# A change to a kernel

A Trainium2 kernel in Tile. Each change is traced through the code before it is run; then its result is given, and at the end why.

## The inputs

From the reference program:

~~~python
D_MODEL = 1024
BATCH = 1
SEQ = 256
DEPTH = 2
HEAD_DIM = 64
BLOCK = 128
A_GROUPS = ((128, 1), (512, 4), (2048, 16))
A_HEADS = 12
A_W = A_HEADS * HEAD_DIM
B_Q_HEADS = 16
B_KV_HEADS = 2
B_WINDOW = 128
B_QW = B_Q_HEADS * HEAD_DIM
B_KVW = B_KV_HEADS * HEAD_DIM
C_HEADS = 8
C_KEY_DIM = 64
C_VAL_DIM = 128
C_CHUNK = 128
C_QK = C_HEADS * C_KEY_DIM
C_V = C_HEADS * C_VAL_DIM
N_BRANCH = 3
D_FF = 2816
ROPE_THETA = 10000.0
LN_EPS = 1e-5
ALPHA = (2.0 * DEPTH) ** 0.25
BETA = (8.0 * DEPTH) ** -0.25
IN_SPLITS = (A_W, A_W, A_W, A_W, A_W, A_W, A_W, A_W, A_W, B_QW, B_KVW, B_KVW, C_QK, C_QK, C_V, C_V, N_BRANCH * D_MODEL)
V_COLS = (2, 5, 8, 11, 14)
IN_COLS = sum(IN_SPLITS)
kernel_name = 'hybrid_dilated_swa_retention_macaron_deepnorm'
_drawn_inputs = setup_inputs
def setup_inputs(seed: int = 0) -> dict:
    key = jax.random.key(seed)
    ks = jax.random.split(key, 20)
    f32 = jnp.float32
    def nrm(k, shape, scale):
        return jax.random.normal(k, shape, f32) * scale
    x = jax.random.normal(ks[0], (BATCH, SEQ, D_MODEL), f32)
    offsets = jax.random.randint(ks[1], (BATCH, 1), 0, 4096, dtype=jnp.int32)
    positions = (jnp.arange(SEQ, dtype=jnp.int32)[None, :] + offsets).astype(jnp.int32)
    col_scale = jnp.concatenate([jnp.full((n,), BETA if i in V_COLS else 1.0, f32) for i, n in enumerate(IN_SPLITS)])
    w_in = nrm(ks[2], (DEPTH, D_MODEL, IN_COLS), D_MODEL ** -0.5) * col_scale
    gate_bias = nrm(ks[3], (DEPTH, N_BRANCH * D_MODEL), 0.02)
    attn_sinks = nrm(ks[4], (DEPTH, B_Q_HEADS), 0.5)
    w_proj_a = nrm(ks[5], (DEPTH, A_W, D_MODEL), BETA * A_W ** -0.5)
    w_proj_b = nrm(ks[6], (DEPTH, B_QW, D_MODEL), BETA * B_QW ** -0.5)
    w_proj_c = nrm(ks[7], (DEPTH, C_V, D_MODEL), BETA * C_V ** -0.5)
    w_out = nrm(ks[8], (DEPTH, D_MODEL, D_MODEL), BETA * D_MODEL ** -0.5)
    ffn1_up = nrm(ks[9], (DEPTH, D_MODEL, 2 * D_FF), D_MODEL ** -0.5)
    ffn1_down = nrm(ks[10], (DEPTH, D_FF, D_MODEL), BETA * D_FF ** -0.5)
    ffn2_up = nrm(ks[11], (DEPTH, D_MODEL, 2 * D_FF), D_MODEL ** -0.5)
    ffn2_down = nrm(ks[12], (DEPTH, D_FF, D_MODEL), BETA * D_FF ** -0.5)
    ln1_g = 1.0 + nrm(ks[13], (DEPTH, D_MODEL), 0.02)
    ln1_b = nrm(ks[14], (DEPTH, D_MODEL), 0.02)
    ln2_g = 1.0 + nrm(ks[15], (DEPTH, D_MODEL), 0.02)
    ln2_b = nrm(ks[16], (DEPTH, D_MODEL), 0.02)
    ln3_g = 1.0 + nrm(ks[17], (DEPTH, D_MODEL), 0.02)
    ln3_b = nrm(ks[18], (DEPTH, D_MODEL), 0.02)
    return {'x': x, 'positions': positions, 'w_in': w_in, 'gate_bias': gate_bias, 'attn_sinks': attn_sinks,
            'w_proj_a': w_proj_a, 'w_proj_b': w_proj_b, 'w_proj_c': w_proj_c, 'w_out': w_out,
            'ffn1_up': ffn1_up, 'ffn1_down': ffn1_down, 'ffn2_up': ffn2_up, 'ffn2_down': ffn2_down,
            'ln1_g': ln1_g, 'ln1_b': ln1_b, 'ln2_g': ln2_g, 'ln2_b': ln2_b, 'ln3_g': ln3_g, 'ln3_b': ln3_b}
def setup_inputs(seed=0):
    import zlib
    import numpy as np
    out = dict(_drawn_inputs(seed))
    spreads = {}
    factors = {'gate_bias': 64.0, 'attn_sinks': 25.19, 'w_proj_a': 4.295, 'w_proj_b': 4.003}
    for name, (base, spread) in spreads.items():
        noise = np.random.default_rng([zlib.crc32(name.encode()), seed]).standard_normal(out[name].shape)
        drawn = base * np.exp(spread * noise) if base else spread * noise
        out[name] = __import__('jax').numpy.asarray(drawn.astype(out[name].dtype))
    for name, factor in factors.items():
        out[name] = (out[name] * factor).astype(out[name].dtype)
    return out
~~~

## The kernel

This version passes the check below. Parts that the changes do not touch are left out, as marked.

~~~python
import math
from collections import deque
from contextlib import ExitStack
import numpy as np
import concourse.bass as bass
import concourse.tile as tile
from concourse import mybir
F32 = mybir.dt.float32
F32R = mybir.dt.float32r
BF16 = mybir.dt.bfloat16
I32 = mybir.dt.int32
AF = mybir.ActivationFunctionType
OP = mybir.AluOpType
PS = bass.MemoryType.PSUM
S, D, DEPTH, DFF = 256, 1024, 2, 2816
# ... lines 16 to 20 left out
OFF_QB = 9 * AW
OFF_KB = OFF_QB + 1024
OFF_CQ = OFF_KB + 256
OFF_CK = OFF_CQ + 512
# ... lines 25 to 32 stand in the diff
    return np.concatenate([np.arange(256 * j, 256 * j + 256), DFF + np.arange(256 * j, 256 * j + 256)])
def a_cols(part, s):
    return part * AW + 256 * s + np.arange(256)
def roped(cols):
    return cols.reshape(-1, 64)[:, HEAD_ORDER].reshape(-1)
def mixer_chunks():
    out = []
    for n in range(2):
        out.append(("cv", n, OFF_CV + 512 * n + np.arange(512)))
    out.append(("cq", 0, roped(OFF_CQ + np.arange(512))))
    out.append(("ck", 0, roped(OFF_CK + np.arange(512))))
# ... lines 44 to 58 stand in the diff
    return ([(0, r)] if r else []) + [(k, 4) for k in range(r, kt, 4)]
def plan():
    out = []
    std = lambda n: 512 * n + np.arange(512)
    def ffn(w):
        for j in range(11):
            out.append((w + "_up", "up", j, up_cols(j), 8))
        for n in range(2):
            out.append((w + "_down", "down", n, std(n), 22))
    ffn("ffn1")
    for kind, arg, cols in mixer_chunks():
        out.append(("w_in", kind, arg, cols, 8))
    gate = lambda b, n: out.append(("w_in", "gate", (b, n), OFF_G + 1024 * b + std(n), 8))
# ... lines 72 to 74 left out
    for n in range(2):
        gate(1, n)
    for b, w, kt in ((2, "w_proj_c", 8), (0, "w_proj_a", 6)):
        for n in range(2):
            gate(b, n)
            proj(b, n, w, kt)
    for n in range(2):
        out.append(("w_out", "out", n, std(n), 8))
    ffn("ffn2")
    return out
def unit_order():
    p = plan()
    units = [(c, k, n) for c, (_, _, _, _, kt) in enumerate(p) for k, n in k_groups(kt)]
# ... lines 88 to 97 stand in the diff
    h = np.arange(HC, dtype=f)
    lg = np.log1p(-np.exp2(f(-5.0) - h))
    i = np.arange(256, dtype=f)
    rel = i[None, :] - np.arange(128, dtype=f)[:, None]
    t = np.exp(lg[:, None, None] * np.maximum(rel, f(0.0)))
    t = np.where(rel >= 0, t, f(0.0)) * f(0.125)
    return np.ascontiguousarray(t.transpose(1, 0, 2)).astype(f)
class Kernel:
    PREP = 3
    STAGE = 3
    SLABS = 8
    def __init__(self, ctx, tc, a):
# ... lines 110 to 112 left out
        self.per = pool("per", bufs=1)
        self.wst = pool("wst", bufs=self.STAGE)
        self.whl = pool("whl", bufs=4)
        self.sml = pool("sml", bufs=4)
        self.acc = pool("acc", bufs=4, space=PS)
        self.pt = pool("pt", bufs=1, space=PS)
# ... lines 119 to 130 stand in the diff
        for g in gens:
            try:
                next(g)
                alive.append(g)
            except StopIteration:
                pass
        return alive
    def tick(self, half):
# ... lines 139 to 150 stand in the diff
    def busy(self):
        return self.waiting or self.fresh or self.pairs or self.tasks[0] or self.tasks[1]
    def drain(self):
        while self.busy():
            self.tick(0)
            self.tick(1)
    def build_units(self):
        self.chunks, self.units = [], []
        off = 0
        for l in range(DEPTH):
            p, us = unit_order()
            base = len(self.chunks)
            for c, (w, kind, arg, cols, kt) in enumerate(p):
# ... lines 164 to 168 left out
        for c, k, n, _ in self.units:
# ... lines 170 to 174 left out
    def dma_until(self, u):
        while self.dma_next <= min(u, len(self.units) - 1):
            _, _, n, off = self.units[self.dma_next]
            t = self.wst.tile([128, 4, 512], F32, name="ws")
# ... lines 179 to 183 left out
    def dma_early(self, v, k):
        _, _, n, off = self.units[v]
        if k == 0:
            self.staged[v] = self.wst.tile([128, 4, 512], F32, name="ws")
# ... lines 188 to 207 left out
    def lo_until(self, u):
        self.hi_until(u)
        while self.lo_next <= min(u, len(self.units) - 1):
# ... lines 211 to 214 left out
            self.nc.vector.tensor_tensor(wl[:, :n], ws[:, :n], wh[:, :n].bitcast(F32), op=OP.subtract)
            self.lo_next += 1
            self.dma_until(v + self.STAGE)
    def mm_unit(self, u, t, mid=None, tick=False):
        nc = self.nc
        c, k0, n, _ = self.units[u]
        ch = self.chunks[c]
        if ch["ps"][t] is None:
            ch["ps"][t] = self.acc.tile([128, 512], F32, name="acc")
# ... lines 224 to 235 stand in the diff
        for i, (c0, c1, f) in enumerate(parts):
            for k in range(n):
                if mid and k == n // 2:
                    mid()
                pairs = f(k0 + k, wh[:, k], wl[:, k])
                for j, (a, b) in enumerate(pairs):
                    first = k0 + k == 0 and i == 0 and j == 0
                    last = ch["left"][t] == 0 and k == n - 1 and j == 2
                    nc.tensor.matmul(ps[:, c0:c1], a, b, start=first, stop=last, skip_group_check=len(parts) > 1)
# ... lines 245 to 249 left out
    def parts(self, ch, t):
        kind = ch["kind"]
        def pairs(k):
            if kind == "down":
                return self.hT[0][:, k], self.hT[1][:, k]
            if kind in ("proj", "out"):
                hi, lo = (self.mT if kind == "out" else self.yT[ch["arg"][0]])[k // 4]
                return hi[:, k % 4], lo[:, k % 4]
            return self.xT[0][:, k], self.xT[1][:, k]
        def tokens(i, order, c0=0, c1=512):
            def f(k, wh, wl):
                h, l = (order(v, i) for v in pairs(k))
                return (l, wh[:, c0:c1]), (h, wl[:, c0:c1]), (h, wh[:, c0:c1])
            return f
        def channels(b):
            def f(k, wh, wl):
                h, l = pairs(k)
                c = slice(128 * b, 128 * b + 128)
# ... lines 268 to 281 stand in the diff
        self.ident = self.per.tile([128, 128], F32, name="ident")
        load = lambda t, n: nc.sync.dma_start(self.x[t][:, 512 * n:512 * n + 512],
                                              a["x"][128 * t:128 * t + 128, 512 * n:512 * n + 512])
        nc.scalar.dma_start(self.ident, a["ident"])
# ... lines 286 to 291 left out
        load(1, 1)
        for v in (1, 2):
            for k in range(4):
# ... lines 295 to 301 stand in the diff
        self.cos = self.per.tile([128, 256], F32, name="cos")
        self.sin = self.per.tile([128, 256], F32, name="sin")
        self.gbias = self.per.tile([128, DEPTH, 3, 8], F32, name="gbias")
        self.st = [self.per.tile([128, 2, 6], F32, name=f"st{t}") for t in range(2)]
    def warm_up(self, n):
        if n == 6:
            self.zero = self.fp.tile([128, 512], BF16, name="zero")
            self.nc.vector.memset(self.zero, 0.0)
            self.warm = self.p1.tile([128, 512], F32, name="S", bufs=2)
        for _ in range(n):
            self.nc.tensor.matmul(self.warm, self.zero[:, :128], self.zero, start=True, stop=True)
    def late_setup(self):
        nc, a, p = self.nc, self.a, self.fp
        sk, ps = a["attn_sinks"], a["pos"]
        pos = p.tile([128, 256], I32, name="pos")
        freq = p.tile([128, 2], F32, name="freq")
        for _ in range(4):
# ... lines 319 to 323 left out
        q.dma_start(self.sink, bass.AP(tensor=sk.tensor, offset=sk.offset, ap=[[0, 128], [HB, DEPTH], [1, HB]]))
        q.dma_start(self.mask, a["mask"])
        for _ in range(6):
# ... lines 327 to 345 left out
        nc.scalar.activation(self.sin, ang, AF.Sin, scale=freq[:, 1:2])
# ... lines 347 to 359 left out
        self.nc.vector.tensor_tensor(lo, ps, hi.bitcast(F32), op=OP.subtract)
    def x_transposes(self, t, js=(0, 1)):
        nc = self.nc
        for j in js:
# ... lines 364 to 368 left out
            sl = lambda v: v[:, 4 * j:4 * j + 4, 128 * t:128 * t + 128]
# ... lines 370 to 373 left out
        nc.vector.scalar_tensor_tensor(xs, xs, scale, ps, op0=OP.mult, op1=OP.add)
        nc.vector.bn_stats(self.st[t][:, n], xs)
    def norm(self, t, eps):
# ... lines 377 to 382 left out
        for n in range(2):
            sl = slice(512 * n, 512 * n + 512)
# ... lines 385 to 407 left out
        ps = self.pt.tile([128, 2, 256], F32, name="T")
# ... lines 409 to 418 left out
    def rope(self, dst, ps):
        nc = self.nc
        n = ps.shape[1]
        t1, t2 = (self.mp.tile([128, 2, 256], F32, name="rt", bufs=3)[:, :n] for _ in range(2))
        trig = lambda v: v[:, None, :].to_broadcast([128, n, 256])
        nc.vector.stream_shuffle(t2, ps, SWAP)
        nc.vector.tensor_tensor(t1, ps, trig(self.cos), op=OP.mult)
        nc.vector.tensor_tensor(t2, t2, trig(self.sin), op=OP.mult)
        dst(t1, t2)
    def roped(self, half, ps, slab, order="nat"):
        dst = slab[:, 2 * half:2 * half + 2]
        ps = ps.rearrange("p (b t) -> p b t", b=2)
        def add(t1, t2):
            if order == "nat":
# ... lines 433 to 491 stand in the diff
    def vb_task(self, vT):
        nc = self.nc
        ps = self.pt.tile([128, 2, 128], F32, name="T")
        for t in range(2):
# ... lines 496 to 691 stand in the diff
        self.roped(t, ps, self.cqk[0])
    def done_ck(self, ch, t, ps):
        if t == 0:
            self.cqk[1] = self.new_slab()
        self.roped(t, ps, self.cqk[1])
        if t == 1:
            for p in range(HC // 2):
                self.queue(self.c_pair(p), "two")
            self.dec = []
            for i in range(2):
                d = self.new_slab()
                self.nc.gpsimd.dma_start(d, self.a["decay"][:, 4 * i:4 * i + 4])
                self.dec.append(d)
    def done_cg(self, ch, t, ps):
        nc, n = self.nc, ch["arg"]
        assert self.c_done >= 4 * n + 4
        z = self.mp.tile([128, 512], F32, name="rt", bufs=3)
        nc.scalar.activation(z, ps, AF.Silu)
        y = self.y[2][:, t, 512 * n:512 * n + 512]
# ... lines 711 to 724 stand in the diff
        Sp = self.two_S()
        Q, K = ([x[64 * e:64 * e + 64, p] for e in range(2)] for x in self.cqk)
        for e in range(2):
# ... lines 728 to 749 stand in the diff
        nc.scalar.activation(r, U, AF.Copy)
        yield
        for i in range(4):
            nc.vector.bn_stats(st[:, i], r[:, i // 2, i % 2])
            nc.vector.bn_aggr(mv[:, i], st[:, i:i + 1])
        rs = self.sml.tile([128, 4], F32, name="crs", bufs=2)
        nc.vector.tensor_scalar(rs, mv[:, :, 1], EPS, None, op0=OP.add)
        nc.gpsimd.tensor_tensor(rs, rs, self.nhalf, op=OP.pow)
        yield
        for i in range(4):
            nc.vector.tensor_scalar(r[:, i // 2, i % 2], r[:, i // 2, i % 2], mv[:, i, 0:1], rs[:, i:i + 1],
                                    op0=OP.subtract, op1=OP.mult)
        self.c_done = 2 * p + 2
        yield
    def pair(self):
        return tuple(self.mp.tile([128, 4, 256], F32R, name="slab", bufs=self.SLABS) for _ in range(2))
    def queue_yT(self, br, nb):
        self.yT[br] = {}
        for half in range(2):
            self.tasks[half].append(self.yT_task(br, range(2 * half, nb, 4)))
    def yT_task(self, br, blocks):
        nc = self.nc
# ... lines 772 to 785 stand in the diff
    def done_gate(self, ch, t, ps):
        nc, (br, n) = self.nc, ch["arg"]
        g = self.mp.tile([128, 512], F32, name="rt", bufs=3)
        self.gate[n, t] = g
        for i in range(2):
            sl = slice(256 * i, 256 * i + 256)
            b = 4 * n + 2 * t + i
            nc.scalar.activation(g[:, sl], ps[:, sl], AF.Sigmoid, bias=self.gbias[:, ch["layer"], br, b:b + 1])
        if br == 1:
            m = self.m[:, 2 * n + t]
            nc.vector.tensor_tensor(m, m, g, op=OP.mult)
# ... lines 797 to 803 stand in the diff
            return
        g = self.gate[n, t]
        nc.vector.tensor_tensor(g, ps, g, op=OP.mult)
        nc.vector.tensor_tensor(m, m, g, op=OP.add)
        if br == 0:
            if t == 0:
                self.mT.append(self.pair())
            hi, lo = self.mT[n]
            self.split(hi[:, 2 * t:2 * t + 2], lo[:, 2 * t:2 * t + 2], m.rearrange("p (b t) -> p b t", b=2))
            if n == 1 and t == 1:
                self.load_gain(self.nc.gpsimd, 2, ch["layer"], [self.mp.tile([128, 1024], F32, name="slab", bufs=self.SLABS)
                                                for _ in range(2)])
    def done_out(self, ch, t, ps):
        n = ch["arg"]
# ... lines 818 to 820 left out
    def open_phase(self, kind, l):
        es = ExitStack()
        if kind == "ffn":
            self.fp = es.enter_context(self.tc.tile_pool(name="ffn", bufs=1, reuse_waits="tile"))
            self.hT = [self.fp.tile([128, 22, 256], F32R, name=f"hT{i}") for i in range(2)]
# ... lines 826 to 833 stand in the diff
        self.build_units()
        self.setup()
        W = 3
        which = {"ffn1": 1, "mix": 2, "ffn2": 3}
        phases = []
        for u, (c, _, _, _) in enumerate(self.units):
            ph = (self.chunks[c]["layer"], self.phase_name(c))
            if not phases or phases[-1][0] != ph:
                phases.append([ph, u, u])
            phases[-1][2] = u + 1
        for i, ((l, name), s, e) in enumerate(phases):
            es = self.open_phase("mix" if name == "mix" else "ffn", l)
            if i == 0:
                first = s + 1
# ... lines 848 to 858 left out
            else:
                first = s + W
# ... lines 861 to 875 left out
            self.drain()
# ... lines 877 to 888 left out
        for t in range(2):
            for n in range(2):
                sl = slice(512 * n, 512 * n + 512)
# ... lines 892 to 900 left out
def host_arrays(inputs):
# ... lines 902 to 904 left out
    for l in range(DEPTH):
        p, us = unit_order()
        mats = {g: get({"ffn1_up": "ffn1_up", "ffn1_down": "ffn1_down"}.get(g, g))[l] for g in {c[0] for c in p}}
        for c, k, n in us:
            g, _, _, cols, _ = p[c]
# ... lines 910 to 942 left out
~~~

## The check

Each version is built for the chip and then run in the instruction-level simulator with its race detector on. The run must end, and the outputs must be finite and agree with the reference within bounds. A version can fail by a data race, a semaphore race, a deadlock, NaN or inf, wrong values, a read of memory that it has not written, or a refusal by the build. The simulator fills memory that was never written with NaN and refuses most reads of bytes that still belong to an earlier tile. Tile gives a tile its slot at its first write; tiles of one tag take their slots in the order in which the code first writes them, while other ready work may be reordered; a deadlock over slots is found when the kernel is built. The race detector takes semaphore waits and drains, with what follows from them, as order. Queue order serves between TensorE's matmuls and transposes, except in the row-tile case below; on another engine it does not order a compute instruction's write after an earlier compute instruction's read, whatever the distance. It also counts as data races, when nothing orders them, two engines on one PSUM bank and 32-partition quadrant, reads included; two matmuls from different row tiles of one tiling mode into one bank and quadrant; and two Pool instructions in which different Q7 cores both read or both write the same 16 partitions, the cores being counted from each operand's start partition. A wait on an engine's compute instruction covers its earlier compute instructions. Most reads of SBUF or PSUM bytes last written under another tensor's name are refused, padding included.

## Change 1, to the kernel above

~~~diff
--- before.py
+++ after.py
@@ -25,8 +25,7 @@
 OFF_CV = OFF_CK + 512
 OFF_CG = OFF_CV + 1024
 OFF_G = OFF_CG + 1024
-PI_ORDER = np.concatenate([np.arange(0, S, 2), np.arange(1, S, 2)])
-NEAR_ORDER = np.concatenate([128 * t + np.arange(c, 128, 2) for t in range(2) for c in range(2)])
+NEAR_ORDER = np.concatenate([np.arange(r, 128, 4) for r in range(4)])
 HEAD_ORDER = np.array([16 * (n // 32) + n % 16 + 32 * (n % 32 // 16) for n in range(64)])
 SWAP = [i ^ 16 for i in range(32)]
 def up_cols(j):
@@ -44,15 +43,15 @@
     for n in range(2):
         out.append(("bq", n, roped(OFF_QB + 512 * n + np.arange(512))))
     aqk = lambda s, g: out.append(("aqk", (s, g), np.concatenate([roped(a_cols(3 * g, s)), roped(a_cols(3 * g + 1, s))])))
-    out.append(("bkv", 0, np.concatenate([roped(OFF_KB + np.arange(128)), OFF_KB + 128 + np.arange(128), a_cols(8, 0)])))
+    out.append(("bkv", 0, np.concatenate([roped(OFF_KB + np.arange(128)), OFF_KB + 128 + np.arange(128), a_cols(2, 0)])))
     for n in range(2):
         out.append(("cg", n, OFF_CG + 512 * n + np.arange(512)))
     for s in range(3):
         for g in range(3):
             aqk(s, g)
-        out.append(("av12", s, np.concatenate([a_cols(2, s), a_cols(5, s)])))
         if s == 1:
-            out.append(("av3", 1, np.concatenate([a_cols(8, 1), a_cols(8, 2)])))
+            out.append(("av0", 0, np.concatenate([a_cols(2, 1), a_cols(2, 2)])))
+        out.append(("avf", s, np.concatenate([a_cols(5, s), a_cols(8, s)])))
     return out
 def k_groups(kt):
     r = kt % 4
@@ -88,10 +87,10 @@
     return p, units
 def masks():
     i = np.arange(256)
-    near = 128 + NEAR_ORDER[:128, None] - i
-    far = PI_ORDER[:128, None] - PI_ORDER[:128]
+    near = 128 + NEAR_ORDER[:, None] - i
+    far = np.arange(128)[:, None] % 64 - i[:64]
     d = i[128:, None] - i
-    ok = [(near >= 0) & (near <= 128), (far >= 0) & (far % 4 == 0), (far >= 0) & (far % 16 == 0), (d >= 0) & (d <= 127)]
+    ok = [(near >= 0) & (near <= 128), far >= 0, (far >= 0) & (far % 4 == 0), (d >= 0) & (d <= 127)]
     return np.ascontiguousarray(np.where(np.concatenate(ok, axis=1), 0.0, NEG).astype(np.float32))
 def decay():
     f = np.float32
@@ -119,12 +118,11 @@
         self.p1 = pool("p1", bufs=1, space=PS)
         self.tasks, self.fresh = [[], []], []
         self.pairs = []
-        self.one = -2
         self.waiting = deque()
         self.now = 0
     def start(self, gen):
         self.fresh.append(gen)
-    def queue(self, gen, kind="one"):
+    def queue(self, gen, kind):
         self.waiting.append((self.now + 2, gen, kind))
     def step(self, gens):
         alive = []
@@ -139,12 +137,10 @@
         self.pairs = self.step(self.pairs)
         alive = self.step(self.tasks[half])
         kind = self.waiting and self.waiting[0][0] <= self.now and self.waiting[0][2]
-        if kind == "one" or kind and half == 1 and self.now >= self.one + 2:
+        if kind == "quad" and not self.pairs or kind and kind != "quad" and half == 1:
             g = self.waiting.popleft()[1]
             next(g)
-            (self.pairs if kind == "pair" else alive).append(g)
-            if kind == "one":
-                self.one = self.now
+            (alive if kind == "two" else self.pairs).append(g)
         self.tasks[half] = alive + self.fresh
         self.fresh = []
         self.now += 1
@@ -224,12 +220,13 @@
         ps = ch["ps"][t]
         wh, wl = self.ready[u]
         if k0 == 0 and t == 0:
-            if ch["kind"] == "av12" and ch["arg"] == 2:
+            if ch["kind"] == "avf" and ch["arg"] == 2:
+                assert self.b_done == 4
                 self.queue_yT(1, 8)
             elif ch["kind"] == "gate" and ch["arg"] == (2, 0):
-                self.drain()
                 self.queue_yT(2, 8)
             elif ch["kind"] == "gate" and ch["arg"] == (0, 0):
+                self.drain()
                 self.queue_yT(0, 6)
         ch["left"][t] -= 1
         parts = self.parts(ch, t)
@@ -268,14 +265,11 @@
                 return (wl[:, c], h), (wh[:, c], l), (wh[:, c], h)
             return f
         nat = lambda v, i: v[:, 128 * i:128 * i + 128]
-        par = lambda v, i: v.rearrange("p (a c) -> p c a", c=2)[:, i]
         if kind in ("cq", "ck", "bq", "aqk", "gate", "proj") or kind == "up" and ch["arg"] > 1 or kind == "bkv" and t == 0:
             return [(256 * b, 256 * b + 256, channels(2 * t + b)) for b in range(2)]
-        if kind == "av12":
-            return [(0, 256, tokens(t, nat, 0, 256)), (256, 512, tokens(t, par, 256, 512))]
         if kind == "bkv":
-            return [(256 * i, 256 * i + 256, tokens(i, par, 256)) for i in range(2)]
-        return [(0, 512, tokens(t, par if kind == "av3" else nat))]
+            return [(256 * i, 256 * i + 256, tokens(i, nat, 256)) for i in range(2)]
+        return [(0, 512, tokens(t, nat))]
     def setup(self):
         nc, a = self.nc, self.a
         self.x = [self.per.tile([128, 1024], F32, name=f"x{t}") for t in range(2)]
@@ -295,7 +289,7 @@
                 self.dma_early(v, k)
         self.dma_until(self.STAGE - 1)
         self.xT = [self.per.tile([128, 8, 256], F32R, name=f"xT{i}") for i in range(2)]
-        self.mask = self.per.tile([128, 768], F32, name="mask")
+        self.mask = self.per.tile([128, 640], F32, name="mask")
         self.sink = self.per.tile([128, DEPTH, HB], F32, name="sink")
         self.nhalf = self.per.tile([128, 4], F32, name="nhalf")
         nc.vector.memset(self.nhalf, -0.5)
@@ -433,59 +427,54 @@
                 self.nc.vector.tensor_tensor(dst, t1, t2, op=OP.add)
                 return
             for b in range(2):
-                if order == "par":
-                    v = lambda x: x[:, b].rearrange("p (a c) -> p c a", c=2)
-                    d = dst[:, b].rearrange("p (c a) -> p c a", c=2)
+                if order == "quad":
+                    v = lambda x: x[:, b].rearrange("p (a c) -> p c a", c=4)
+                    d = dst[:, b].rearrange("p (c a) -> p c a", c=4)
                 else:
-                    v = lambda x: x[:, b].rearrange("p (t a c) -> p t c a", t=2, c=2)
-                    d = dst[:, b].rearrange("p (t c a) -> p t c a", t=2, c=2)
+                    v = lambda x: x[:, b].rearrange("p (t a c) -> p t c a", t=2, c=4)
+                    d = dst[:, b].rearrange("p (t c a) -> p t c a", t=2, c=4)
                 self.nc.vector.tensor_tensor(d, v(t1), v(t2), op=OP.add)
         self.rope(add, ps)
-    def split_heads(self, r, hi, lo):
-        nc = self.nc
-        own = (slice(0, 64), slice(64, 128))
-        to = lambda e, i: (own[e] if i == 0 else own[1 - e],) if hi is lo else own
-        head = lambda v, p, e: v.rearrange("p (b e) t -> p e b t", e=2)[p, e]
-        for e in range(2):
-            for p in to(e, 0):
-                nc.scalar.activation(head(hi, p, e), r[own[e]], AF.Copy)
-        yield
-        for e in range(2):
-            for p in to(e, 1):
-                nc.vector.tensor_tensor(head(lo, p, e), r[own[e]], head(hi, own[e], e).bitcast(F32), op=OP.subtract)
-        yield
     def new_slab(self):
         return self.mp.tile([128, 4, 256], F32, name="slab", bufs=self.SLABS)
-    def new_y(self):
-        return self.mp.tile([128, 2, 1024], F32, name="y", bufs=3)
+    def new_y(self, form="p (t c) -> p t c", n=2):
+        d = dict(zip("bt" if n == 8 else "tc", (n, 2048 // n)))
+        return self.mp.tile([128, 2048], F32, name="y", bufs=3).rearrange(form, **d)
     def done_aqk(self, ch, t, ps):
         s, g = ch["arg"]
         if t == 0:
             self.aqk[s, g] = self.new_slab()
-        self.roped(t, ps, self.aqk[s, g], "par" if g else "nat" if t else "near")
-    def va(self, s):
-        if s not in self.av:
-            self.av[s] = self.mp.tile([128, 3, 2, 256], F32, name="va", bufs=2)
-        return self.av[s]
-    def done_av12(self, ch, t, ps):
-        s = ch["arg"]
-        self.nc.scalar.activation(self.va(s)[:, 0:2, t], ps.rearrange("p (g c) -> p g c", g=2), AF.Copy)
-        if t == 1 and s != 1:
-            self.queue_a(s)
-    def done_av3(self, ch, t, ps):
-        for s in (1, 2):
-            self.nc.scalar.activation(self.va(s)[:, 2, t], ps[:, 256 * s - 256:256 * s], AF.Copy)
+        self.roped(t, ps, self.aqk[s, g], "quad" if g else "nat" if t else "near")
+    def done_av0(self, ch, t, ps):
+        if t == 0:
+            self.vn = self.mp.tile([128, 2, 2, 256], F32, name="vn")
+        self.nc.scalar.activation(self.vn[:, :, t], ps.rearrange("p (s c) -> p s c", s=2), AF.Copy)
+    def done_avf(self, ch, t, ps):
+        nc, s = self.nc, ch["arg"]
+        if t == 0:
+            self.vf[s] = self.mp.tile([128, 4, 256], F32, name="va", bufs=2)
+            self.stage = self.new_slab().rearrange("p (t g) c -> p t g c", t=2)
+        nc.scalar.activation(self.stage[:, t], ps.rearrange("p (g c) -> p g c", g=2), AF.Copy)
+        for r in range(4):
+            for g in range(2):
+                p0 = 64 * g + 32 * t
+                nc.gpsimd.dma_start(self.vf[s][p0:p0 + 32, r], self.stage[r::4, t, g])
         if t == 1:
-            self.queue_a(1)
+            self.queue(self.a_quad(s), "quad")
     def done_bkv(self, ch, t, ps):
         nc = self.nc
         if t == 1:
-            self.y[0] = self.new_y()
-            nc.scalar.activation(self.y[0][:, :, 768:], ps.rearrange("p (t c) -> p t c", t=2), AF.Copy)
+            self.y[0] = self.new_y("p (b t) -> p b t", 8)
+            nc.scalar.activation(self.y[0][:, 6:8], ps.rearrange("p (t c) -> p t c", t=2), AF.Copy)
             return
-        self.kb = tuple(self.mp.tile([128, 2, 256], F32R, name=f"kb{i}") for i in range(2))
-        self.vb = self.mp.tile([128, 2, 128], F32, name="vb", bufs=1)
-        self.rope_split(ps[:, None, :256], *self.kb)
+        self.kb = self.mp.tile([128, 2, 256], F32, name="kb")
+        self.vb = self.mp.tile([128, 2, 128], F32, name="vb")
+        def add(t1, t2):
+            for n in range(2):
+                r = slice(64 * n, 64 * n + 64)
+                for e in range(2):
+                    nc.vector.tensor_tensor(self.kb[64 * e:64 * e + 64, n], t1[r, 0], t2[r, 0], op=OP.add)
+        self.rope(add, ps[:, None, :256])
         vT = self.mp.tile([128, 512], F32, name="rt", bufs=3)
         nc.scalar.activation(vT[:, :256], ps[:, 256:], AF.Copy)
         self.start(self.vb_task(vT))
@@ -496,196 +485,195 @@
             nc.tensor.transpose(ps[:, t], vT[:, 128 * t:128 * t + 128], self.ident)
         nc.scalar.activation(self.vb, ps, AF.Copy)
         yield
-    def queue_a(self, s):
-        for item in (self.near_pair, self.far_pair):
-            for b in range(2):
-                self.queue(item(s, b), "pair")
-    def at(self):
-        return self.mp.tile([128, 512], F32, name="at", bufs=4)
-    def transpose_p(self, P, n):
-        nc = self.nc
-        ps = self.pt.tile([128, 512], F32, name="T")
-        for i in range(n):
-            nc.tensor.transpose(ps[:, 128 * i:128 * i + 128], P[:, 128 * i:128 * i + 128], self.ident)
-        nc.scalar.activation(P[:, :128 * n], ps[:, :128 * n], AF.Copy)
-    def softmax(self, P, Sp, cols, masks, nm, den):
-        nc = self.nc
-        mx = self.sml.tile([128, 2], F32, name="mx")
-        for t in range(2):
-            nc.vector.tensor_tensor_reduce(out=P[:, cols[t]], in0=Sp[:, cols[t]], in1=masks[t], op0=OP.add, op1=OP.max,
-                                           scale=1.0, scalar=-3e38, accum_out=mx[:, t:t + 1])
-        nc.vector.tensor_scalar(nm, mx, -0.125, None, op0=OP.mult)
-        for t in range(2):
-            nc.scalar.activation(P[:, cols[t]], P[:, cols[t]], AF.Exp, bias=nm[:, t:t + 1], scale=0.125, accum_out=den[:, t:t + 1])
+    def probs(self):
+        i = self.n_probs % 3
+        self.n_probs += 1
+        p = self.far_probs() if i == 2 else self.mp.tile([128, 768], F32, name="an", bufs=2)
+        return p[:, :768].rearrange("p (e k) -> p e k", e=2)
+    def far_probs(self):
+        return self.mp.tile([128, 1024], F32, name="af")
     def two_S(self):
         return [self.p1.tile([128, 512], F32, name="S", bufs=2) for _ in range(2)]
-    def near_pair(self, s, b):
-        nc = self.nc
-        if b == 0:
-            self.a_near[s] = self.sml.tile([128, 2, 2, 4], F32, name="near", bufs=2)
-            self.a_stat[s] = self.sml.tile([128, 2, 2, 2, 4], F32, name="stat", bufs=2)
-        near, stat = self.a_near[s], self.a_stat[s]
-        own = (slice(0, 64), slice(64, 128))
-        k = self.aqk[s, 0]
+    def transpose_p(self, P, lo, hi, spare=False):
+        nc = self.nc
+        ps = self.p1.tile([128, 512], F32, name="S", bufs=2) if spare else self.pt.tile([128, 512], F32, name="T")
+        for i in range(lo, hi):
+            nc.tensor.transpose(ps[:, 128 * (i - lo):128 * (i - lo) + 128], P[:, 128 * i:128 * i + 128], self.ident)
+        nc.scalar.activation(P[:, 128 * lo:128 * hi], ps[:, :128 * (hi - lo)], AF.Copy)
+    def pair_scores(self, q, k):
         Sp = self.two_S()
         for t in range(2):
-            for e, r in enumerate(own):
-                nc.tensor.matmul(Sp[e][:, 128 * t:128 + 256 * t], k[r, b, 128 * t:128 * t + 128],
-                                 k[r, 2 + b, :128 * t + 128], start=True, stop=True)
-        P = []
+            for e in range(2):
+                r = slice(64 * e, 64 * e + 64)
+                self.nc.tensor.matmul(Sp[e][:, 128 * t:128 + 256 * t], q[r, 128 * t:128 * t + 128],
+                                      k[r, :128 * t + 128], start=True, stop=True)
+        return Sp
+    def masked(self, P, Sp, mask, mx):
+        self.nc.vector.tensor_tensor_reduce(out=P, in0=Sp, in1=mask, op0=OP.add, op1=OP.max, scale=1.0, scalar=-3e38,
+                                            accum_out=mx)
+    def exp(self, P, nm, den):
+        self.nc.scalar.activation(P, P, AF.Exp, bias=nm, scale=0.125, accum_out=den)
+    TILES = (slice(0, 128), slice(128, 384))
+    def near_scores(self, s, b, stat):
+        nc = self.nc
+        k = self.aqk[s, 0]
+        Sp = self.pair_scores(k[:, b], k[:, 2 + b])
+        P = self.probs()
+        mx = self.sml.tile([128, 2, 2], F32, name="mx")
         for e in range(2):
-            P.append(self.at())
-            h = 2 * b + e
-            self.softmax(P[e], Sp[e], (slice(0, 128), slice(128, 384)), (self.mask[:, 128:256], self.mask[:, 0:256]),
-                         near[:, 0, :, h], near[:, 1, :, h])
-        yield
-        yield
-        self.transpose_p(P[0], 3)
-        yield
-        self.transpose_p(P[1], 3)
-        if b == 1:
             for t in range(2):
-                for c in range(2):
-                    nc.vector.tensor_copy(stat[own[t], :, 0, c], near[own[c], :, t])
-        yield
-        if b == 0:
-            self.a_u[s] = self.p1.tile([128, 2, 4, 64], F32, name="U")
-        U = self.a_u[s]
-        for e in range(2):
-            h = 2 * b + e
-            v = self.av[s][:, 0, :, 64 * h:64 * h + 64]
-            nc.tensor.matmul(U[:, 0, h], P[e][:, 0:128], v[:, 0], start=True, stop=True)
-            nc.tensor.matmul(U[:, 1, h], P[e][:, 128:256], v[:, 0], start=True, stop=False)
-            nc.tensor.matmul(U[:, 1, h], P[e][:, 256:384], v[:, 1], start=False, stop=True)
-            if h == 3:
-                for t in range(2):
-                    for c in range(2):
-                        nc.scalar.activation(self.y[0][own[t], c, 256 * s:256 * s + 256].rearrange("p (h d) -> p h d", d=64),
-                                             U[own[c], t], AF.Copy)
-        yield
-    def far_pair(self, s, b):
-        nc = self.nc
-        stat = self.a_stat[s]
-        own = (slice(0, 64), slice(64, 128))
-        Sp = self.two_S()
-        for t in range(2):
-            tq = slice(128 * t, 128 * t + 128)
-            for g in (1, 2):
-                k = self.aqk[s, g]
-                for e, r in enumerate(own):
-                    nc.tensor.matmul(Sp[e][:, 256 * t + 128 * g - 128:256 * t + 128 * g], k[r, b, tq], k[r, 2 + b, tq],
-                                     start=True, stop=True)
-        P = []
-        for e in range(2):
-            P.append(self.at())
-            h = 2 * b + e
-            self.softmax(P[e], Sp[e], (slice(0, 256), slice(256, 512)), (self.mask[:, 256:512],) * 2,
-                         stat[:, 0, 1, :, h], stat[:, 1, 1, :, h])
-        yield
-        yield
-        self.transpose_p(P[0], 4)
-        yield
-        self.transpose_p(P[1], 4)
-        if b == 1:
-            top = self.sml.tile([128, 2, 4], F32, name="top", bufs=2)
-            f = self.a_f = self.sml.tile([128, 2, 2, 4], F32, name="f", bufs=2)
-            w = self.sml.tile([128, 2, 2, 4], F32, name="w", bufs=2)
-            nc.vector.tensor_tensor(top, stat[:, 0, 0], stat[:, 0, 1], op=OP.min)
-            for g in range(2):
-                nc.vector.tensor_tensor(f[:, g], top, stat[:, 0, g], op=OP.subtract)
-            nc.scalar.activation(f, f, AF.Exp)
-            nc.vector.tensor_tensor(w, f, stat[:, 1], op=OP.mult)
-            nc.vector.tensor_tensor(top, w[:, 0], w[:, 1], op=OP.add)
-            nc.vector.reciprocal(top, top)
-            for g in range(2):
-                nc.vector.tensor_tensor(f[:, g], f[:, g], top, op=OP.mult)
-        yield
-        if b == 0:
-            self.a_u[s] = self.p1.tile([128, 2, 4, 64], F32, name="U")
-        U = self.a_u[s]
+                self.masked(P[:, e, self.TILES[t]], Sp[e][:, self.TILES[t]], self.mask[:, 128 - 128 * t:256], mx[:, t, e:e + 1])
+        nc.vector.tensor_scalar(stat[:, 0, :, 2 * b:2 * b + 2], mx, -0.125, None, op0=OP.mult)
         for e in range(2):
             h = 2 * b + e
             for t in range(2):
-                for g in (1, 2):
-                    if s == 0 and g == 2:
-                        v = self.y[0][:, t, 768 + 64 * h:832 + 64 * h]
-                    else:
-                        v = self.av[s][:, g, t, 64 * h:64 * h + 64]
-                    i = 2 * t + g - 1
-                    nc.tensor.matmul(U[:, t, h], P[e][:, 128 * i:128 * i + 128], v, start=g == 1, stop=g == 2)
-            if h == 3:
-                z = self.mp.tile([128, 512], F32, name="rt", bufs=3)
+                self.exp(P[:, e, self.TILES[t]], stat[:, 0, t, h:h + 1], stat[:, 1, t, h:h + 1])
+        return P
+    def far_scores(self, s, stat):
+        nc = self.nc
+        Sp = self.two_S()
+        for b in range(2):
+            for rp in range(2):
+                for g in range(2):
+                    k = self.aqk[s, g + 1]
+                    c0 = 256 * b + 128 * rp + 64 * g
+                    for e in range(2):
+                        for c in range(2):
+                            r = slice(64 * e, 64 * e + 64)
+                            tq = slice(64 * (2 * rp + c), 64 * (2 * rp + c) + 64)
+                            nc.tensor.matmul(Sp[e][64 * c:64 * c + 64, c0:c0 + 64], k[r, b, tq], k[r, 2 + b, tq],
+                                             start=True, stop=True)
+        P = self.far_probs()
+        mx = self.sml.tile([128, 2, 4], F32, name="fx")
+        for b in range(2):
+            for e in range(2):
+                h = 2 * b + e
+                for rp in range(2):
+                    c0 = 256 * b + 128 * rp
+                    self.masked(P[:, 256 * h + 128 * rp:256 * h + 128 * rp + 128], Sp[e][:, c0:c0 + 128],
+                                self.mask[:, 256:384], mx[:, rp, h:h + 1])
+        nc.vector.tensor_scalar(stat[:, 0], mx, -0.125, None, op0=OP.mult)
+        for h in range(4):
+            for rp in range(2):
+                self.exp(P[:, 256 * h + 128 * rp:256 * h + 128 * rp + 128], stat[:, 0, rp, h:h + 1], stat[:, 1, rp, h:h + 1])
+        return P
+    def a_quad(self, s):
+        nc = self.nc
+        new = lambda n: self.sml.tile([128, 2, 2, 4], F32, name=n, bufs=2)
+        near, far, moved, f, w = (new(n) for n in ("near", "far", "moved", "af", "aw"))
+        places = [(slice(32 * r, 32 * r + 32), t, slice(64 * (r % 2) + 32 * t, 64 * (r % 2) + 32 * t + 32), r // 2)
+                  for r in range(4) for t in range(2)]
+        P = []
+        for b in range(2):
+            P.append(self.near_scores(s, b, near))
+            yield
+            yield
+        F = self.far_scores(s, far)
+        yield
+        for rows, t, to, rp in places:
+            nc.vector.tensor_copy(moved[to, :, rp], near[rows, :, t])
+        top = self.sml.tile([128, 2, 4], F32, name="top", bufs=2)
+        nc.vector.tensor_tensor(top, moved[:, 0], far[:, 0], op=OP.min)
+        for g, x in enumerate((moved, far)):
+            nc.vector.tensor_tensor(f[:, g], top, x[:, 0], op=OP.subtract)
+        nc.scalar.activation(f, f, AF.Exp)
+        for g, x in enumerate((moved, far)):
+            nc.vector.tensor_tensor(w[:, g], f[:, g], x[:, 1], op=OP.mult)
+        nc.vector.tensor_tensor(top, w[:, 0], w[:, 1], op=OP.add)
+        nc.vector.reciprocal(top, top)
+        for g in range(2):
+            nc.vector.tensor_tensor(f[:, g], f[:, g], top, op=OP.mult)
+        fn = self.sml.tile([128, 2, 4], F32, name="fn", bufs=2)
+        for rows, t, to, rp in places:
+            nc.vector.tensor_copy(fn[rows, t], f[to, 0, rp])
+        yield
+        for b in range(2):
+            for e in range(2):
                 for t in range(2):
-                    v = lambda x: x.rearrange("p (h d) -> p h d", d=64)
-                    y = v(self.y[0][:, t, 256 * s:256 * s + 256])
-                    bc = lambda g: self.a_f[:, g, t, :, None].to_broadcast([128, 4, 64])
-                    zt = v(z[:, 256 * t:256 * t + 256])
-                    nc.vector.tensor_tensor(zt, U[:, t], bc(1), op=OP.mult)
-                    nc.vector.tensor_tensor(y, y, bc(0), op=OP.mult)
-                    nc.vector.tensor_tensor(y, y, zt, op=OP.add)
-        yield
+                    sl = P[b][:, e, self.TILES[t]]
+                    nc.vector.tensor_scalar(sl, sl, fn[:, t, 2 * b + e:2 * b + e + 1], None, op0=OP.mult)
+        for h in range(4):
+            for rp in range(2):
+                sl = F[:, 256 * h + 128 * rp:256 * h + 128 * rp + 128]
+                nc.vector.tensor_scalar(sl, sl, f[:, 1, rp, h:h + 1], None, op0=OP.mult)
+        yield
+        for x, n in ((P[0], 6), (P[1], 6), (F, 8)):
+            x = x.rearrange("p e k -> p (e k)") if n == 6 else x
+            self.transpose_p(x, 0, 4)
+            self.transpose_p(x, 4, n, spare=True)
+            yield
+        yield
+        self.a_values(s, P, F)
+    def a_values(self, s, P, F):
+        nc = self.nc
+        U = self.p1.tile([128, 2, 256], F32, name="U")
+        near = self.y[0][:, 6:8] if s == 0 else self.vn[:, s - 1]
+        mm = lambda out, v, p, first, last: nc.tensor.matmul(out, v, p, start=first, stop=last, skip_group_check=True)
+        for b in range(2):
+            head = lambda e: (U[64 * e:64 * e + 64, b], slice(64 * (2 * b + e), 64 * (2 * b + e) + 64), P[b][:, e],
+                              F[:, 256 * (2 * b + e):256 * (2 * b + e) + 256])
+            for e in range(2):
+                u, v, p, _ = head(e)
+                mm(u.rearrange("p (r t a) -> p t r a", r=4, t=2), near[:, 0, v], p[:, 0:256], True, False)
+            for e in range(2):
+                u, v, p, _ = head(e)
+                mm(u.rearrange("p (r t a) -> p t r a", r=4, t=2)[:, 1], near[:, 1, v], p[:, 256:384], False, False)
+            for r in range(4):
+                for e in range(2):
+                    u, v, _, p = head(e)
+                    mm(u[:, 64 * r:64 * r + 64], self.vf[s][:, r, v], p[:, 64 * r:64 * r + 64], False, r == 3)
+        nc.scalar.activation(self.y[0][:, 2 * s:2 * s + 2].rearrange("p b (a r) -> p b r a", r=4),
+                             U.rearrange("p b (r a) -> p b r a", r=4), AF.Copy)
     def done_bq(self, ch, t, ps):
         n = ch["arg"]
         if t == 0:
-            self.bq[n] = self.pair()
+            self.bq[n] = self.new_slab()
             if n == 0:
-                self.y[1] = self.new_y()
-        q = self.bq[n][t]
-        self.rope_split(ps.rearrange("p (b t) -> p b t", b=2), q, q)
-    def rope_split(self, ps, hi, lo):
-        def add(t1, t2):
-            self.nc.vector.tensor_tensor(t1, t1, t2, op=OP.add)
-            gen = self.split_heads(t1, hi, lo)
-            next(gen)
-            self.start(gen)
-        self.rope(add, ps)
-    def b_item(self, n, h):
+                self.y[1] = self.new_y("p (b t) -> p b t", 8)
+        self.roped(t, ps, self.bq[n])
+    def b_pair(self, n, b):
         nc, l = self.nc, self.layer
-        q = h // 4
-        if h % 4 == 0:
-            self.b_den[n, q] = self.sml.tile([128, 2, 4], F32, name="bden", bufs=2)
-            self.b_es[n, q] = self.sml.tile([128, 2, 4], F32, name="bes", bufs=2)
-        den, es = self.b_den[n, q], self.b_es[n, q]
-        Q = self.bq[n][h // 4][:, h % 4]
-        Sp = self.p1.tile([128, 512], F32, name="S", bufs=2)
-        cols = (slice(0, 128), slice(128, 384))
-        for t in range(2):
-            for i in (1, 0):
-                nc.tensor.matmul(Sp[:, cols[t]], Q[:, 128 * t:128 * t + 128], self.kb[i][:, n, :128 * t + 128],
-                                 start=i == 1, stop=i == 0)
-        P = self.at()
-        mx = self.sml.tile([128, 2], F32, name="bmx")
-        mask = (self.mask[:, 640:768], self.mask[:, 512:768])
-        for t in range(2):
-            nc.vector.tensor_tensor_reduce(out=P[:, cols[t]], in0=Sp[:, cols[t]],
-                                           in1=mask[t], op0=OP.add, op1=OP.max, scale=1.0, scalar=-3e38, accum_out=mx[:, t:t + 1])
-        sk = self.sink[:, l, 8 * n + h:8 * n + h + 1]
-        nc.vector.tensor_scalar(mx, mx, 0.125, sk, op0=OP.mult, op1=OP.max)
-        nm = self.sml.tile([128, 2], F32, name="bnm")
+        Sp = self.pair_scores(self.bq[n][:, b], self.kb[:, n])
+        P = self.b_p[n, b] = self.probs()
+        mx, nm, den, es = (self.sml.tile([128, 2, 2], F32, name=x) for x in ("bmx", "bnm", "bden", "bes"))
+        h = 8 * n + 2 * b
+        for e in range(2):
+            sk = self.sink[:, l, h + e:h + e + 1]
+            for t in range(2):
+                self.masked(P[:, e, self.TILES[t]], Sp[e][:, self.TILES[t]], self.mask[:, 512 - 128 * t:640], mx[:, e, t:t + 1])
+            nc.vector.tensor_scalar(mx[:, e], mx[:, e], 0.125, sk, op0=OP.mult, op1=OP.max)
         nc.vector.tensor_scalar(nm, mx, -1.0, None, op0=OP.mult)
-        for t in range(2):
-            nc.scalar.activation(P[:, cols[t]], P[:, cols[t]], AF.Exp, bias=nm[:, t:t + 1], scale=0.125,
-                                 accum_out=den[:, t, h % 4:h % 4 + 1])
-        nc.scalar.activation(es[:, :, h % 4], mx, AF.Exp, bias=sk, scale=-1.0)
-        yield
-        self.transpose_p(P, 3)
-        yield
-        if h % 4 == 0:
-            self.b_u[n, q] = self.p1.tile([128, 2, 4, 64], F32, name="U")
-        U = self.b_u[n, q]
+        for e in range(2):
+            sk = self.sink[:, l, h + e:h + e + 1]
+            for t in range(2):
+                self.exp(P[:, e, self.TILES[t]], nm[:, e, t:t + 1], den[:, e, t:t + 1])
+            nc.scalar.activation(es[:, e], mx[:, e], AF.Exp, bias=sk, scale=-1.0)
+        yield
+        nc.vector.tensor_tensor(den, den, es, op=OP.add)
+        nc.vector.reciprocal(den, den)
+        for e in range(2):
+            for t in range(2):
+                sl = P[:, e, self.TILES[t]]
+                nc.vector.tensor_scalar(sl, sl, den[:, e, t:t + 1], None, op0=OP.mult)
+        yield
+        x = P.rearrange("p e k -> p (e k)")
+        self.transpose_p(x, 0, 4)
+        yield
+        self.transpose_p(x, 4, 6)
+        if b % 2 == 0:
+            return
+        yield
+        U = self.p1.tile([128, 2, 256], F32, name="U")
         v = self.vb[:, :, 64 * n:64 * n + 64]
-        nc.tensor.matmul(U[:, 0, h % 4], P[:, 0:128], v[:, 0], start=True, stop=True)
-        nc.tensor.matmul(U[:, 1, h % 4], P[:, 128:256], v[:, 0], start=True, stop=False)
-        nc.tensor.matmul(U[:, 1, h % 4], P[:, 256:384], v[:, 1], start=False, stop=True)
-        if h % 4 == 3:
-            nc.vector.tensor_tensor(den, den, es, op=OP.add)
-            rd = self.sml.tile([128, 2, 4], F32, name="brd", bufs=2)
-            nc.vector.reciprocal(rd, den)
-            for t in range(2):
-                c0 = 512 * n + 256 * q
-                nc.vector.tensor_tensor(self.y[1][:, t, c0:c0 + 256].rearrange("p (h d) -> p h d", d=64),
-                                        U[:, t], rd[:, t, :, None].to_broadcast([128, 4, 64]), op=OP.mult)
-        yield
+        for i in range(2):
+            p = self.b_p[n, b - 1 + i]
+            for j in range(2):
+                for e in range(2):
+                    u = U[64 * e:64 * e + 64, i]
+                    nc.tensor.matmul(u[:, 128 * j:], v[:, j], p[:, e, 256 * j:256 + 128 * j], start=j == 0, stop=j == 1,
+                                     skip_group_check=True)
+        nc.scalar.activation(self.y[1][:, 4 * n + b - 1:4 * n + b + 1], U, AF.Copy)
+        self.b_done += 1
     def done_cq(self, ch, t, ps):
         if t == 0:
             self.cqk = [self.new_slab(), None]
@@ -711,14 +699,14 @@
         nc.vector.tensor_tensor(y, y, z, op=OP.mult)
         if n == 1 and t == 1:
             for i in range(2):
-                for h in range(8):
-                    self.queue(self.b_item(i, h))
+                for b in range(4):
+                    self.queue(self.b_pair(i, b), "pair")
     def done_cv(self, ch, t, ps):
         n = ch["arg"]
         if n == 0 and t == 0:
             self.y[2] = self.new_y()
         if t == 0:
-            self.cv[n] = self.mp.tile([128, 2, 512], F32, name="va", bufs=2)
+            self.cv[n] = self.mp.tile([128, 4, 256], F32, name="va", bufs=2).rearrange("p (t a) c -> p t (a c)", t=2)
         self.nc.scalar.activation(self.cv[n][:, t], ps, AF.Copy)
     def c_pair(self, p):
         nc = self.nc
@@ -728,22 +716,21 @@
             nc.tensor.matmul(Sp[e][:, 0:256], K[e][:, 0:128], Q[e], start=True, stop=True)
         for e in range(2):
             nc.tensor.matmul(Sp[e][:, 256:384], K[e][:, 128:256], Q[e][:, 128:256], start=True, stop=True)
-        A = []
+        A = self.probs()
         for e in range(2):
             h = 2 * p + e
-            A.append(self.at())
             dec = self.dec[h // 4][:, h % 4]
-            nc.vector.tensor_tensor(A[e][:, 0:256], Sp[e][:, 0:256], dec, op=OP.mult)
-            nc.vector.tensor_tensor(A[e][:, 256:384], Sp[e][:, 256:384], dec[:, 0:128], op=OP.mult)
+            nc.vector.tensor_tensor(A[:, e, 0:256], Sp[e][:, 0:256], dec, op=OP.mult)
+            nc.vector.tensor_tensor(A[:, e, 256:384], Sp[e][:, 256:384], dec[:, 0:128], op=OP.mult)
         yield
         yield
         U = self.p1.tile([128, 2, 2, 128], F32, name="U")
         for e in range(2):
             h = 2 * p + e
             v = self.cv[h // 4][:, :, 128 * (h % 4):128 * (h % 4) + 128]
-            nc.tensor.matmul(U[:, 0, e], A[e][:, 0:128], v[:, 0], start=True, stop=True)
-            nc.tensor.matmul(U[:, 1, e], A[e][:, 128:256], v[:, 0], start=True, stop=False)
-            nc.tensor.matmul(U[:, 1, e], A[e][:, 256:384], v[:, 1], start=False, stop=True)
+            nc.tensor.matmul(U[:, 0, e], A[:, e, 0:128], v[:, 0], start=True, stop=True)
+            nc.tensor.matmul(U[:, 1, e], A[:, e, 128:256], v[:, 0], start=True, stop=False)
+            nc.tensor.matmul(U[:, 1, e], A[:, e, 256:384], v[:, 1], start=False, stop=True)
         st = self.sml.tile([128, 4, 6], F32, name="cst", bufs=2)
         mv = self.sml.tile([128, 4, 2], F32, name="cmv", bufs=2)
         r = self.y[2].rearrange("p t (h d) -> p t h d", d=128)[:, :, 2 * p:2 * p + 2]
@@ -772,14 +759,14 @@
         for b in blocks:
             if b // 4 not in self.yT[br]:
                 self.yT[br][b // 4] = self.pair()
-            ps = self.pt.tile([128, 2, 256], F32, name="T")
-            for i in range(2):
-                for t in range(2):
-                    if br == 0:
-                        dst = ps[:, i].rearrange("p (a c) -> p c a", c=2)[:, t]
-                    else:
-                        dst = ps[:, i, 128 * t:128 * t + 128]
-                    nc.tensor.transpose(dst, self.y[br][:, t, 128 * (b + i):128 * (b + i) + 128], self.ident)
+            if br == 2:
+                ps = self.pt.tile([128, 2, 256], F32, name="T")
+                for i in range(2):
+                    for t in range(2):
+                        nc.tensor.transpose(ps[:, i, 128 * t:128 * t + 128],
+                                            self.y[br][:, t, 128 * (b + i):128 * (b + i) + 128], self.ident)
+            else:
+                ps = self.y[br][:, b:b + 2]
             hi, lo = self.yT[br][b // 4]
             self.split(hi[:, b % 4:b % 4 + 2], lo[:, b % 4:b % 4 + 2], ps)
             yield
@@ -797,7 +784,7 @@
     def done_proj(self, ch, t, ps):
         nc, (br, n) = self.nc, ch["arg"]
         if br == 1 and n == 0 and t == 0:
-            self.m = self.mp.tile([128, 4, 512], F32, name="y", bufs=3)
+            self.m = self.mp.tile([128, 2048], F32, name="y", bufs=3).rearrange("p (n c) -> p n c", n=4)
         m = self.m[:, 2 * n + t]
         if br == 1:
             nc.scalar.activation(m, ps, AF.Copy)
@@ -826,8 +813,9 @@
         else:
             self.mp = es.enter_context(self.tc.tile_pool(name="mix", bufs=1, reuse_waits="tile"))
             self.layer = l
-            self.aqk, self.av, self.a_near, self.a_stat, self.a_u, self.y, self.bq = {}, {}, {}, {}, {}, {}, {}
-            self.b_den, self.b_es, self.b_u, self.cv, self.yT, self.gate = {}, {}, {}, {}, {}, {}
+            self.aqk, self.vf, self.y, self.bq = {}, {}, {}, {}
+            self.b_p, self.cv, self.yT, self.gate = {}, {}, {}, {}
+            self.b_done = self.n_probs = 0
             self.mT = []
         return es
     def run(self):
~~~

### Trace

1. Hunks in order.
 - Orders: `PI_ORDER` goes; `NEAR_ORDER` becomes 128 entries by residue mod 4.
 - Chunks: `av12`/`av3` become `av0`/`avf`; `bkv` carries `a_cols(2, 0)`.
 - `masks`: 256+64+64+256 = 640 columns.
 - Scheduler: kinds "two", "pair" and "quad"; `self.one` goes.
 - `mm_unit`: `assert self.b_done == 4`; the drain moves to gate (0, 0).
 - `parts`: every token chunk uses `nat`. `setup`: mask 640 wide.
 - `roped`: "quad" order. `split_heads` goes. `new_y` takes a form.
 - `done_av0`/`done_avf`: tags `vn` and `va`, a stage slab, Pool-queue DMAs.
 - `done_bkv`: `kb` is one F32 tile, each KV head in both halves.
 - A path: `probs`, `far_probs`, `near_scores`, `far_scores`, `a_quad`, `a_values`; tags `an` (2 slots) and `af` (1 slot), banks S, T, U.
 - `b_pair` replaces `b_item`; `c_pair` takes its tile from `probs`; `yT_task` reads y directly for branches 0 and 1; `open_phase` zeroes `b_done` and `n_probs`.

2. Do the masks match their slices? Near tile t=0 takes `128:256`, t=1 takes `0:256`. Far takes `256:384`, two blocks of 64. B takes `512:640` and `384:640`. The widths 128, 256, 128, 128, 256 equal the `TILES` and far widths, so the masks close.

3. Do token orders agree? "near" puts token 128t+4a+r at 128t+32r+a. "quad" puts token 4a+r at 64r+a. In `a_values` the view `(r t a) -> t r a` sends near column (t, r, a) to 64r+32t+a, which is quad order. The final copy writes `(a r) -> r a`, back to token order. `vf` row 64g+32t+a of block r comes from `stage[r::4, t, g]`, token 128t+4a+r, matching the transposed far columns (g, k). The orders agree.

4. Do matmuls from different row tiles share a bank and quadrant? `pair_scores` and `far_scores` take rows 64e and write `Sp[e]`, one 2 KiB tile per e, so each row tile has its own bank. `a_values` contracts over 128 rows; e only picks output partitions. No conflict.

5. Does one `start=True` in U damage another group? The Trainium skill's PSUM page says such a matmul clears the bits of the whole bank over the quadrants written. In `a_values`, all matmuls of b=0 come before the start of b=1, and e=0 and e=1 lie in different quadrants. The first matmul per (b, e) writes all 256 columns, and the later ones add. In `b_pair`, i=0 and e=0 runs j=0, e=1 runs j=0, then both run j=1 before i=1 starts. The accumulation closes.

6. Operands. `moved[to, ...]` is copied from `near[rows]`, 32 aligned partitions with one SBUF input. `kb` adds `t1[r]` and `t2[r]`, which start in the same quadrant. `split` of y reads SBUF. `stage[r::4]` steps partitions in dim 0, and only in a DMA. Nothing illegal is found in the printed lines; the body of `split` is mostly left out.

7. The `va` ring: `cv[0]`, `cv[1]`, `vf[0]`, `vf[1]`, `vf[2]` over two slots. `cg` asserts c_done of 4, then 8, before `avf` 0, so both cv tiles are read by then. `vf[2]` needs `a_quad(0)` finished, a quad of 12 steps queued five chunks earlier. There is no cycle by itself.

8. Slabs: two for cqk, two for decay, two for bq, then aqk (0,0) and (0,1) fill eight slots. aqk (0,2), stage 0, aqk (1,0), (1,1), (1,2) and stage 1 take slots freed by the C pairs and B pairs, which depend on none of them. The sequence progresses.

9. The probability tiles. `probs` takes `i = self.n_probs % 3`, and for i == 2 calls `far_probs`, whose tag `af` has no `bufs` and so has the `mix` pool's single slot. Does that collide with `F = self.far_scores(...)`, which calls `far_probs` directly without counting?
 - Four `c_pair` calls take counts 0–3: an, an, af, an.
 - Eight `b_pair` calls take 4–11: an, af, an, an, af, an, an, af. Each is finished with its tile without needing a later one.
 - They all start before any quad, because `waiting` is first in, first out, B is queued at `done_cg` n=1, and a quad starts only with `not self.pairs`.
 - `a_quad(0)`: count 12 gives i=0, an; count 13 gives i=1, an; F takes af. Three tiles, three slots, which fits.
 - `a_quad(1)`: count 14 gives i=2, so `P[0]` takes af. Count 15 gives i=0, an. Then F asks for af while `P[0]` holds it.

10. Can `P[0]` be released before F is written? `P[0]` is read later by the `fn` scaling, by `transpose_p(x, 0, 4)` and by `a_values`. The scaling needs `fn`, from `f`, from `far[:, 0]`, from `mx`, the `accum_out` of the `masked` calls whose output is F. So F's first write waits for the release of `P[0]`, that release waits for the scaling, and the scaling waits for F. Reordering cannot undo a data dependence.

11. Could the count differ? `n_probs` is set only in `open_phase` and raised only in `probs`; unprinted lines are unchanged and cannot name a new attribute. Interleaving does not alter the total of 12 before the first quad. `a_quad(2)` would repeat the fault: counts 16 and 17 give an, af, then F again af.

12. Remaining: the `y` ring has three slots for `y[2]`, `y[0]`, `y[1]`, and m takes the slot that branch 1's `yT_task` frees first. `b_done` reaches 4 after four odd B pairs, well before `avf` 2. Neither adds a fault.

13. Weighing: masks, orders, PSUM groups and row tiles hold. The one-slot tag `af` asked for twice within `a_quad(1)` is a cycle on every schedule, and slot deadlocks are found at the build, before any value is computed. The forecast is a deadlock over the slot of `af`.

Verdict before the run: it deadlocks (chance of passing: 4 in 100).

### Result

The version deadlocked.

~~~text
DeadlockException: Deadlock detected!
Tile af_4660 (needed by I-4662, InstCustomDveAnt from kernel.py::512) is waiting for a slot of tag 'af' (without tag= or offset=, a tile's tag is its name) of pool 'mix' (bufs=1); all of that tag's slots are held by af_4474.
Tile ws_4750 (needed by I-4751, InstDMACopy from kernel.py::177) is waiting for a slot of tag 'ws' (without tag= or offset=, a tile's tag is its name) of pool 'wst' (bufs=3); all of that tag's slots are held by ws_4437, ws_4527, ws_4600.
If the tiles on a line above must be live at the same time, raise bufs= for their tag or give some of them another tag.
  line 927, in kernel: with tile.TileContext(nc) as tc:
~~~

## Trying a fix

Steps 9 and 10 found this fault. The waiting `af_4660` is `F` in `a_quad(1)`, first written by `masked` at I-4662; `af_4474`, holding the one slot, is its `P[0]`, count 14. The `ws` line likely follows. Near tiles must come from `an` whatever the count.

~~~diff
--- before.py
+++ after.py
@@ -519,5 +519,5 @@
         k = self.aqk[s, 0]
         Sp = self.pair_scores(k[:, b], k[:, 2 + b])
-        P = self.probs()
+        P = self.mp.tile([128, 768], F32, name="an", bufs=2).rearrange("p (e k) -> p e k", e=2)
         mx = self.sml.tile([128, 2, 2], F32, name="mx")
         for e in range(2):
~~~

Every quad now holds two `an` tiles and one `af` tile, exactly the three existing slots, and no new space is claimed. C and B pairs keep their rotation and end before the first quad. The remaining risk is a fault hidden behind the deadlock: values, or slots of `slab` when the transposed outputs interleave with the last quad. The orders and accumulation groups recount cleanly, so a pass is likelier. Chance of passing: 80 in 100.

The patched version passed the check.

The pass confirms that each near tile can take a slot of `an` in every quad; the patched version was not run on a chip. It cures the fault, giving up only the rotation for near tiles. By the code, raising `n_probs` for F in `far_scores` would be another way to the same end: the near tiles would then have counts 12, 13, 15, 16, 18 and 19, all `an`. This was not run.

## Why change 1 failed

The rule comes from the check and the message: a tag with one slot cannot serve two tiles that must be live together. Before the change, `near_pair` and `far_pair` drew on tag `at` with four slots, and only the small statistics and y passed between them: `near_pair` could finish with its probabilities before any far tile was written. Merging them in `a_quad` made the near tiles wait for the far maxima.

On a chip. The build stops while the instructions are being ordered, so no program exists and nothing reaches a chip.

The trace in hindsight. Steps 9 and 10 decided it; the counts 12 to 17 and the slots they map to recount correctly.

Step 7 is false in "queued five chunks earlier": `avf` 2 comes nine chunks after `avf` 0 (three `aqk`, `av0`, `avf` 1, three `aqk`, `avf` 2), and `a_quad(0)` is queued at the end of `avf` 0.

Step 9 is false in "Each is finished with its tile without needing a later one": `b_pair` with even b returns early, and the next pair's `self.b_p[n, b - 1 + i]` still reads its tile. The two of each couple hold different slots (an/af, an/an, af/an, an/af), so this stops nothing.

Step 6 left the body of `split` open. The patched version keeps that code, so its pass settles the checker's view of it.

To carry over. When a rotating counter hands out a single-slot tag that other code also requests directly, run the counter through every consumer to the last, and check whether two tiles of that tag must be live together.
